# A change to a kernel

A Trainium2 kernel in raw Bass. Each change is traced through the code before it is run; then its result is given, and at the end why.

## The inputs

From the reference program:

~~~python
D_MODEL = 1024
BATCH = 1
SEQ = 256
DEPTH = 2
CHUNK = 64
EPS = 1e-6
ROPE_BASE = 10000.0
RET_HEADS = 4
RET_DIM = 128
RET_VDIM = 128
ATT_HEADS = 8
ATT_DIM = 64
ATT_LEFT_CHUNKS = 8
REL_CLIP = 128
REL_SIZE = CHUNK - 1 + REL_CLIP + 1
SB_HEADS = 16
SB_DIM = 64
SB_BLOCK = 128
N_EXPERTS = 16
N_GROUPS = 4
TOP_K = 2
D_EXPERT = 512
N_EVEN = (DEPTH + 1) // 2
N_ODD = DEPTH // 2
RET_W = RET_HEADS * RET_DIM
RET_VW = RET_HEADS * RET_VDIM
ATT_W = ATT_HEADS * ATT_DIM
EVEN_IN = 2 * RET_W + 2 * RET_VW + 3 * ATT_W
EVEN_MIX = RET_VW + ATT_W
EVEN_SPLITS = (RET_W, 2 * RET_W, 2 * RET_W + RET_VW, 2 * RET_W + 2 * RET_VW,
               2 * RET_W + 2 * RET_VW + ATT_W, 2 * RET_W + 2 * RET_VW + 2 * ATT_W)
SB_W = SB_HEADS * SB_DIM
ODD_IN = 3 * SB_W
HEAD_DIM = 64
N_A_LAYERS = DEPTH // 2
N_B_LAYERS = DEPTH - N_A_LAYERS
MEM_LEN = 256
MEM_HEADS = 4
MEM_W = MEM_HEADS * HEAD_DIM
RWKV_HEADS = (D_MODEL - MEM_W) // HEAD_DIM
RWKV_W = RWKV_HEADS * HEAD_DIM
BLOCK = 128
def setup_inputs(seed=0):
    out = dict(first_inputs(seed))
    for name, value in second_inputs(seed + 1).items():
        if name != "x":
            out[name + "_2"] = value
    return out
def setup_inputs(seed=0):
    import zlib
    import numpy as np
    out = dict(_drawn_inputs(seed))
    spreads = {}
    factors = {'att_q_norm_g': 8.0,
     'att_k_norm_g': 3.64,
     'ffn_pre_norm_2': 4.765,
     'mix_norm_2': 3.517,
     'ffn_post_norm_2': 5.769,
     'mem_norm_2': 8.0,
     'mem_q_norm_2': 8.0,
     'mem_k_norm_2': 8.0,
     'a_w_up_2': 5.368,
     'a_a0_2': 3.176,
     'a_kk_scale_2': 64.0,
     'a_k_a_2': 6.016,
     'a_lnx_g_2': 52.633,
     'a_lnx_b_2': 64.0,
     'b_q_norm_2': 8.0,
     'kv_norm_2': 22.355,
     'kv_k_norm_2': 21.697,
     'rel_bias_2': 17.36}
    for name, (base, spread) in spreads.items():
        noise = np.random.default_rng([zlib.crc32(name.encode()), seed]).standard_normal(out[name].shape)
        drawn = base * np.exp(spread * noise) if base else spread * noise
        out[name] = __import__('jax').numpy.asarray(drawn.astype(out[name].dtype))
    for name, factor in factors.items():
        out[name] = (out[name] * factor).astype(out[name].dtype)
    return out
~~~

## The kernel

This version passes the check below. Parts that the changes do not touch are left out, as marked.

~~~python
from contextlib import ExitStack
import math
import numpy as np
import concourse.bass as bass
from concourse import mybir
F32 = mybir.dt.float32
F32R = mybir.dt.float32r
BF16 = mybir.dt.bfloat16
U32 = mybir.dt.uint32
ALU = mybir.AluOpType
ACT = mybir.ActivationFunctionType
AX = mybir.AxisListType
P = 128
T = 256
NT = T // P
D = 1024
KD = D // P
EPS = 1e-6
LNX_EPS = 64e-5
NEG = -1e30
RAW = 3
PIECE = 2048
CHUNK = 64
EVEN_W = 3584
ODD_W = 3072
A_W = 2816
SHIFT_TILES = 20
NE = 16
DFF = 2816
HC = 256
MOE_CHUNKS = NE * 512 // HC
FFN_CHUNKS = DFF // HC
ADA_W = 6 * D
ADA_HALF = ADA_W // 2
# ... lines 35 to 40 stand in the diff
    i = np.arange(P)
    c = {}
    same = (i[:, None] // CHUNK) == (i[None, :] // CHUNK)
    jj, tt = i[:, None], i[None, :]
    lower = np.array([[float(j < e) for j in range(4)] for e in range(4)]).reshape(1, 16)
    keep = np.concatenate([
        np.eye(P), np.ones((P, P)), np.where(jj >= tt, -1.0, 0.0), -np.ones((P, P)),
        (jj <= tt) & same, same, (i < 64)[:, None], (i >= 64)[:, None], np.repeat(lower, P, 0)], 1).astype(f)
    lv = [((jj >> (l + 1)) == (tt >> (l + 1))) & (((jj >> l) & 1) == 0) & (((tt >> l) & 1) == 1)
          for l in range(6)]
    rw_masks = np.concatenate(lv[1:] + [lv[0], lv[0].T, (jj < tt) & same], 1).astype(f)
    tok = np.arange(T)
    dec = []
    for h in range(4):
        lg = np.log(1.0 - 2.0 ** (-5.0 - h))
        m = np.exp(lg * np.abs(tok[None, :] - tok[:, None])) * (128.0 ** -0.5)
        m = m * ((tok[:, None] // CHUNK) <= (tok[None, :] // CHUNK))
        dec.append(np.concatenate([m[:P], m[P:, P:]], 1))
    inv = (10000.0 ** (-np.arange(0, 128, 2, dtype=np.float32) / np.float32(128))).astype(f)
    ang = (tok.astype(f)[:, None] * inv[None, :]).astype(f)
    rope = np.concatenate([np.cos(ang).reshape(2, P, 64).transpose(1, 0, 2).reshape(P, 128),
                           np.sin(ang).reshape(2, P, 64).transpose(1, 0, 2).reshape(P, 128)], 1)
    am = np.where((tok[None, :] // CHUNK) <= (tok[:, None] // CHUNK), 0.0, NEG)
    even = np.concatenate([np.concatenate(dec, 1), rope, am[:P, :P][::-1], am[P:][::-1]], 1).astype(f)
# ... lines 65 to 83 left out
class Plan:
# ... lines 85 to 94 left out
    def add(self, kind, what, free):
# ... lines 96 to 104 left out
    def ada(self, row, third):
        self.ada_order.append((len(self.pieces), row, third))
        self.add("ada", ADA_PER_ROW * row + third, ("ada_used", len(self.ada_order)))
    def gemm(self, name, width, cols=256, between=()):
        g = dict(base=self.gemm_chunks, n=-(-width // 512), width=width, pieces=[], cols=cols, split=self.split)
        between = list(between)
        for o in range(0, width, cols):
            self.split += 1
            g["pieces"].append(len(self.pieces))
            self.add("gemm", (name, o), ("w_lo", self.split))
# ... lines 115 to 122 left out
    def swiglu(self, name, n):
# ... lines 124 to 130 left out
        for kind, c in order:
            self.split += 1
            self.add(kind, (name, c), ("w_lo", self.split))
        self.swi_chunks += n
def plan():
    p = Plan()
    for row in range(KD):
        p.ada(row, 0)
    p.gemm("even_in", EVEN_W, between=[(row, third) for row in range(KD) for third in (1, 2)])
# ... lines 140 to 160 left out
SPLITS = {"n_even": 4, "even_mix": 4, "n_moe0": 4, "n_odd": 4, "odd_mix": 4, "n_moe1": 4, "n_pre0": 4, "n_mem0": 4,
# ... lines 162 to 164 left out
SPLIT_OF = {"even_in": "n_even", "even_out": "even_mix", "odd_in": "n_odd", "odd_out": "odd_mix", "mem0": "n_mem0",
            "a_in": "n_mix0", "a_out": "a_mix", "kv": "n_kv", "mem1": "n_mem1", "b_q": "n_mix1", "b_out": "b_mix"}
HT, XN, PROJ, ROWS, WORK = 0, 2048, 4096, 11264, 15360
POOL = 24576
NORMS = ["n_even", "n_moe0", "n_odd", "n_moe1", "n_pre0", "n_mem0", "n_mix0", "n_post0", "n_kv", "n_pre1",
         "n_mem1", "n_mix1", "n_post1"]
JOB_BASE = {"att": 0, "mem0": 16, "mem1": 24, "dil": 32}
def build(nc, a, out):
    ctx = ExitStack()
    with ctx:
# ... lines 175 to 177 left out
        def sem(name):
            if name not in sems:
                sems[name] = ctx.enter_context(nc.semaphore(name))
            return sems[name]
        scratch_bias = nc.dram_tensor("bias_rows", [20, 512], F32, kind="Internal").ap()
# ... lines 183 to 185 left out
        h_hi = sb("h_hi", [P, KD, T], F32R)
        h_lo = sb("h_lo", [P, KD, T], F32R)
# ... lines 188 to 192 left out
        gcols = sb("gcols", [P, 13, KD])
        rcols = sb("rcols", [P, 50])
        omu = sb("omu", [P, SHIFT_TILES])
        mcols = sb("mcols", [P, 2, 4, KD])
        mgain = sb("mgain", [P, 4, KD])
        cact = sb("cact", [P, KD])
# ... lines 199 to 201 left out
        router_w = sb("router_w", [P, KD, NE])
        router_b = sb("router_b", [P, NE])
        psum = ctx.enter_context(nc.psum_tensor("psum", [P, 8, 512], F32))
        def bank(b, n=1):
            return psum[:, b, :] if n == 1 else psum[:, b:b + n, :].rearrange("p b n -> p (b n)")
        def view(off, *dims):
            n = int(np.prod(dims))
            v = pool[:, off:off + n]
            if len(dims) == 2:
                return v.rearrange("p (a b) -> p a b", a=dims[0])
            if len(dims) == 3:
                return v.rearrange("p (a b c) -> p a b c", a=dims[0], b=dims[1])
            return v
        off = 0
        K = {}
        for nm, w in (("ident", 128), ("ones", 128), ("neg_from", 128), ("neg_ones", 128), ("chunk_incl", 128),
                      ("head_ones", 128), ("head_cols", 2), ("lower", 16)):
# ... lines 219 to 221 left out
        hT = view(HT, KD, T)
# ... lines 223 to 247 left out
        NGAIN = {"n_even": mgain[:, 0, :], "n_moe0": mgain[:, 1, :], "n_odd": mgain[:, 2, :],
# ... lines 249 to 252 left out
        NSHIFT = {"n_even": mcols[:, 0, 0, :], "n_moe0": mcols[:, 0, 2, :], "n_odd": mcols[:, 1, 0, :],
                  "n_moe1": mcols[:, 1, 2, :]}
        XSEEN = {"n_even": 0, "n_moe0": 1, "n_odd": 2, "n_moe1": 3, "n_pre0": 4, "n_mem0": 0, "n_mix0": 5,
                 "n_post0": 6, "n_kv": 7, "n_pre1": 7, "n_mem1": 0, "n_mix1": 8, "n_post1": 9}
        proj_e = view(PROJ, NT, EVEN_W)
        decay_t = view(WORK, 4, 384)
        rope_c = view(WORK + 1536, NT, 64)
        rope_s = view(WORK + 1664, NT, 64)
        att_ban = view(WORK + 1792, 384)
        qk_t = view(WORK + 2176, 8, T)
        ret_s = view(WORK + 4224, 2, 384)
        att_p = view(WORK + 4992, 2, 768)
        att_pt = view(WORK + 6528, 768)
        anti = view(WORK + 7296, P)
        rot_a = view(WORK + 4992, 2, 512)
        rot_b = view(WORK + 6016, 2, 512)
# ... lines 269 to 271 left out
        qf = view(PROJ, KD, T)
        kf = view(PROJ + 2048, KD, T)
        v_o = view(PROJ + 4096, NT, D)
        SBW = WORK
# ... lines 276 to 280 left out
        comb_b = view(WORK, NE, T)
        hid = [view(WORK + 4096, 2, HC), view(WORK + 4608, 2, HC)]
        comb_t = view(WORK + 5120, T)[0:NE, :]
        ada1 = view(WORK + 6144, ADA_HALF)
        rt = view(WORK + 5376, 512)
# ... lines 286 to 288 left out
        mem_kv = view(WORK, NT, 512)
# ... lines 290 to 292 left out
        W = [view(WORK + 1536 * i, 6, T) for i in range(6)]
        Wf = [view(WORK + 1536 * i, 1536) for i in range(6)]
        Fr, Fk, Fv = F[:, 0:6, :], F[:, 6:12, :], F[:, 12:18, :]
        rw_reset = view(XN, T)
        v_tok, b_tok, k_tok = (view(WORK + 1536 * i, NT, 768) for i in range(3))
        TT = view(ROWS, 6, 4, P)
        U = view(WORK + 6144, NT, 768)
# ... lines 300 to 314 left out
        kd = view(WORK, NT, 768)
        q_d = view(PROJ + 3072, NT, D)
        qd_t = view(PROJ + 5120, 8, T)
        def bias_dil(g, h, t):
            o = WORK + 384 * (4 * g + h)
# ... lines 320 to 389 left out
        def _(sp):
# ... lines 391 to 403 left out
            def static_piece(n):
# ... lines 405 to 409 left out
                if kind == "ada":
                    src = a["ada_w"][0].rearrange("(p t) n -> p (t n)", t=KD)
# ... lines 412 to 427 left out
                else:
# ... lines 429 to 431 left out
                    load(n, src, 2 if kind == "down" else KD)
            ada_1 = a["ada_w"][1].rearrange("(p t) (h n) -> p t h n", t=KD, h=2)
            def ada_half(t, h, before):
                src = ada_1[:, t, h, :]
                sp.wait_ge(sem("ada_used"), ADA_PIECES + before)
                sp.dma_start(ada1, src).then_inc(sem("ada1_landed"), 16)
            def moe(name):
# ... lines 439 to 446 left out
                with sp.Fori(0, loops - 1) as i:
                    for q in range(4):
                        r = 2 + 3 * q
                        for j, (kind, e, half) in enumerate((("gate", 2 * i + 2 + (q + 1) // 2, (q + 1) % 2),
# ... lines 451 to 454 left out
                            load(first + r + j, src, 2 if kind == "down" else KD)
# ... lines 456 to 481 left out
        def _(pl):
            pl.dma_start(cact[:, :], a["c"].rearrange("a (p t) -> p (a t)", t=KD)).then_inc(sem("c_in"), 16)
            pl.dma_start(x[:, :, :], a["x"].rearrange("a (t p) d -> p (a t) d", p=P)).then_inc(sem("x_in"), 16)
            pl.dma_start(keep[:, :], a["c_keep"]).then_inc(sem("keep_in"), 16)
            pl.dma_start(gcols[:, :, :], a["gain_cols"].rearrange("p (n k) -> p n k", k=KD)).then_inc(sem("cols_in"), 16)
# ... lines 487 to 498 left out
            hot = view(WORK + 2176, 4, 512)
            pl.dma_start(hot[:, 0:2, :], a["c_hot_rel"].rearrange("(k p) n -> p k n", p=P)).then_inc(sem("hot_in"), 16)
            pl.dma_start(hot[0:32, 2, :], a["c_hot_t5"]).then_inc(sem("hot_in"), 16)
            pl.dma_start(hot[0:12, 3, :], a["c_ban"]).then_inc(sem("hot_in"), 16)
            pl.dma_start(view(WORK + 4224, 2, 8), a["rel_t"].rearrange("(k p) n -> p k n", p=P)).then_inc(sem("hot_in"), 16)
            pl.dma_start(view(WORK + 4240, 12)[0:32, :], a["rel_bias_2"]).then_inc(sem("hot_in"), 16)
            pl.dma_start(view(WORK, 2176), a["c_even"]).then_inc(sem("even_in"), 16)
            pl.wait_ge(sem("bias_rows"), 2)
            pl.dma_start(scratch_bias[0:8, :], view(WORK + 4256, 512)[0:8, :]).then_inc(sem("bias_out"), 16)
            pl.dma_start(scratch_bias[8:20, :], view(WORK + 4768, 512)[0:12, :]).then_inc(sem("bias_out"), 16)
# ... lines 509 to 521 left out
            for h in range(8):
                for t in range(NT):
                    b_ = bias_att(h, t)
                    pl.tensor_tensor(b_, b_, att_ban[:, 0:P] if t == 0 else att_ban[:, P:384], ALU.add)\
# ... lines 526 to 572 left out
        for nm, bl in TRS.items():
# ... lines 574 to 579 left out
        def _(pe):
            def transposes(nm, *ready):
                for r in ready:
                    pe.wait_ge(sem(r[0]), r[1])
                for i, (srcs, _) in enumerate(TRS[nm]):
                    B = TR_BASE[nm] + i
                    e = B - 4
                    if e >= 0:
                        pe.wait_ge(sem("tr_act" if e % 2 == 0 else "tr_dve"), e // 2 + 1)
                    for k, src in enumerate(srcs):
                        m = pe.transpose(bank(4 + B % 4)[:, P * k:P * k + P], src, ident)
                    m.then_inc(sem("tr_done"), 1)
            def transposed(nm):
                na, nd = tr_counts(nm)
                if na > 0:
                    pe.wait_ge(sem("tr_act"), na)
                if nd > 0:
                    pe.wait_ge(sem("tr_dve"), nd)
            def norm(nm):
                n = NORMS.index(nm)
                pe.wait_ge(sem("norm_xn"), 2 * (n + 1))
                for b in range(4):
                    for k in range(2):
                        for t in range(NT):
                            j = 2 * b + k
# ... lines 605 to 610 stand in the diff
                g = PL.gemms[nm]
                split = SPLIT_OF[nm]
                pe.wait_ge(sem("h_split_lo"), SPLIT_BASE[split] + SPLITS[split])
                for c in range(g["n"]):
                    G = g["base"] + c
                    kind = gemm_dst(nm, c)[0]
                    if G >= 4:
                        for e in EVAC[G - 4]:
                            pe.wait_ge(sem(e[0]), e[1])
                    pair, cols = 2 * (G % 4), g["cols"]
                    ks = PIECE // cols
                    for o in range(512 * c, min(512 * c + 512, g["width"]), cols):
                        n = g["split"] + o // cols
                        pe.wait_ge(sem("w_lo"), n + 1)
                        wh, wl = (w[:, n % 3, :].rearrange("p (k n) -> p k n", k=ks) for w in (w_hi, w_lo))
                        lo = o - 512 * c
                        for f in range(2):
                            fs = slice(P * f, P * f + P)
                            dst = bank(pair + lo // 256)[:, T * f:T * f + T] if kind in ("feat", "shift") else \
                                bank(pair + f)[:, lo:lo + cols]
                            for k in range(ks):
                                for q, (wt, ht) in enumerate(((wh, h_hi), (wh, h_lo), (wl, h_hi))):
                                    lhs, rhs = (wt[:, k, fs], ht[:, k, :]) if kind in ("feat", "shift") else \
                                        (ht[:, k, fs], wt[:, k, :])
                                    m = pe.matmul(dst, lhs, rhs, start=k == 0 and q == 0, stop=k == ks - 1 and q == 2)
                        m.then_inc(sem("w_used"), 1)
            def swiglu(nm):
                s = PL.swi[nm]
                G0, U0 = s["base"], s["split"]
                def zero_products(start):
                    for b in range(4):
                        m = pe.matmul(bank(b), zbf[:, :], spread, start=start, stop=not start, skip_group_check=True)
                    if not start:
                        m.then_inc(sem("sums_done"), 1)
                def gate_up(c, q, n, j, r):
                    pe.wait_ge(sem("w_lo"), U0 + n + 1)
                    pe.wait_ge(sem("silu_done" if j == 0 else "hid_ready"), max(G0 + c, 1) if isinstance(c, int) else G0 + c)
                    wh, wl = (w[:, (U0 + r) % 3, :].rearrange("p (k n) -> p k n", k=KD) for w in (w_hi, w_lo))
                    for f in range(2):
                        for k in range(KD):
# ... lines 651 to 653 left out
                            m = pe.matmul(o, wl[:, k, fs], h_hi[:, k, :], start=False, stop=k == KD - 1)
                    m.then_inc(sem("w_used"), 1)
                def down(c, q, n, r):
# ... lines 657 to 660 left out
                    for f in range(2):
                        for t in range(NT):
                            ts = slice(P * t, P * t + P)
                            for h in range(2):
                                o, hs = bank(2 * t + h), slice(512 * h, 512 * h + 512)
                                for lhs, rhs in ((hh, wh), (hh, wl), (hl, wh)):
                                    m = pe.matmul(o, lhs[:, f, ts], rhs[:, f, hs], start=False, stop=False,
                                                  skip_group_check=True)
# ... lines 669 to 685 left out
                last = s["n"] - 1
                down(last, last % 4, 3 * last + 2, 2)
# ... lines 688 to 724 left out
                                                 att_p[:, (j - 1) % 2, o:o + P], ident)
                                k += 1
                        m.then_inc(sem("att_pt"), 1)
            def modulation(layer, columns, rows):
                def sums(col, n):
                    third, o = col // PIECE, col % PIECE
                    return acc_0[third][:, o:o + n] if layer == 0 else acc[:, col:col + n]
                for j in columns:
                    for k in range(KD):
                        m = pe.matmul(bank(4)[:, KD * j + k:KD * j + k + 1], sums(D * (0, 1, 3, 4)[j] + P * k, P),
                                      K["ones"][:, 0:1], start=True, stop=True)
                m.then_inc(sem("mod_cols"), 1)
                for j in rows:
                    for h in range(2):
                        m = pe.matmul(bank(2 * j + h), K["ones"], sums(D * (2, 5)[j] + 512 * h, 512),
                                      start=True, stop=True)
                if rows:
                    m.then_inc(sem("mod_rows"), 1)
            pe.wait_ge(sem("keep_in"), 16)
            pe.wait_ge(sem("hot_in"), 80)
            hot = view(WORK + 2176, 4, 512)
            for k in range(2):
                m = pe.matmul(bank(6)[0:8, :], view(WORK + 4224, 2, 8)[:, k, :], hot[:, k, :], start=k == 0, stop=k == 1)
# ... lines 748 to 755 stand in the diff
            pe.wait_ge(sem("ada_used"), ADA_PIECES)
            for e in moved("even_in", 6) + moved("even_in", 5) + moved("even_in", 4) + moved("even_in", 3):
                pe.wait_ge(sem(e[0]), e[1])
            modulation(0, (2, 3), (0, 1))
            pe.wait_ge(sem("rotated"), 1)
            pe.wait_ge(sem("mod_moved"), 2)
            pe.wait_ge(sem("mod_rows_in"), 2)
            transposes("ret_qk")
            transposed("ret_qk")
            for h in range(5):
                if h < 4:
                    if h > 1:
                        pe.wait_ge(sem("ret_decayed"), h - 1)
                    o = bank(h % 2)
                    pe.matmul(o[:, 0:T], qk_t[:, 4 + h, 0:P], qk_t[:, h, :], start=True, stop=True)
                    pe.matmul(o[:, T:T + P], qk_t[:, 4 + h, P:T], qk_t[:, h, P:T], start=True, stop=True)\
                      .then_inc(sem("ret_scores"), 1)
                if h >= 1:
                    g = h - 1
                    pe.wait_ge(sem("ret_decayed"), g + 1)
                    if g > 1:
                        pe.wait_ge(sem("ret_moved"), g - 1)
                    o = bank(2 + g % 2)
# ... lines 779 to 790 left out
            def router(layer):
                pe.wait_ge(sem("x_new"), 1 + 2 * layer)
                for t in range(NT):
                    for k in range(KD):
                        m = pe.matmul(bank(4)[:, NE * t:NE * t + NE], hT[:, k, P * t:P * t + P], router_w[:, k, :],
                                      start=k == 0, stop=k == KD - 1)
# ... lines 797 to 803 left out
                    m = pe.matmul(bank(e // 2)[:, T * (e % 2):T * (e % 2) + T],
                                  bc(ident[0:NE, e:e + 1], [NE, P]), comb_t, start=True, stop=True)
                    if e % 2:
                        m.then_inc(sem("comb_ps"), 1)
                pe.wait_ge(sem("comb_act"), 4 * (layer + 1))
                pe.wait_ge(sem("comb_dve"), 4 * (layer + 1))
            norm("n_moe0")
            router(0)
            swiglu("moe0")
            pe.wait_ge(sem("ada_used"), ADA_PIECES + ADA_HALVES)
            pe.wait_ge(sem("x_new"), 2)
            modulation(1, (0, 1, 2, 3), (0, 1))
            norm("n_odd")
            gemm("odd_in")
            for e in moved("odd_in", 5):
                pe.wait_ge(sem(e[0]), e[1])
            for s_ in range(18):
                if s_ < 16:
                    h = s_
                    half = slice(64 * (h % 2), 64 * (h % 2) + 64)
                    kk, qq = kf[half, h // 2, :], qf[half, h // 2, :]
                    if h > 1:
                        pe.wait_ge(sem("sb_soft"), h - 1)
                    if h > 1:
# ... lines 828 to 836 stand in the diff
                        if not last:
                            m.then_inc(sem("sb_z"), 1)
                if 1 <= s_ <= 16:
                    h = s_ - 1
                    pe.wait_ge(sem("sb_masked"), h + 1)
                    o, sp_ = bank(2 + h % 2), sb_sp[h % 2]
                    pe.matmul(o[:, 0:P], K["neg_from"], sp_[:, 0:P], start=False, stop=False, skip_group_check=True)
                    pe.matmul(o[:, P:T], K["neg_from"], sp_[:, P:T], start=False, stop=False, skip_group_check=True)
                    pe.matmul(o[:, P:T], K["neg_ones"], sp_[:, T:T + P], start=False, stop=False,
                              skip_group_check=True)
                    pe.matmul(o[:, T:T + P], K["neg_from"], sp_[:, T:T + P], start=False, stop=True,
                              skip_group_check=True).then_inc(sem("sb_sums"), 1)
                if s_ >= 2:
                    h = s_ - 2
                    pe.wait_ge(sem("sb_weights"), h + 1)
                    if h > 1:
                        pe.wait_ge(sem("sb_out"), h - 1)
                    o, av = bank(4 + h % 2), sb_a[h % 2]
                    v = v_o[:, :, 64 * h:64 * h + 64]
                    pe.matmul(o[:, 0:64], av[:, 0:P], v[:, 0, :], start=True, stop=True)
                    pe.matmul(o[:, 64:128], av[:, P:T], v[:, 0, :], start=True, stop=False)
                    pe.matmul(o[:, 64:128], av[:, T:T + P], v[:, 1, :], start=False, stop=True)\
                      .then_inc(sem("sb_pv"), 1)
            transposes("odd_mix", ("sb_out", 16))
# ... lines 861 to 1028 left out
            gemm("b_out")
            norm("n_post1")
            swiglu("post1")
        @block.scalar
        def _(act):
            done = [0]
            def step(ins):
                done[0] += 1
                ins.then_inc(sem("act_step"), 1)
                act.wait_ge(sem("act_step"), done[0])
            def norm(nm):
                n = NORMS.index(nm)
                if nm == "n_even":
                    act.wait_ge(sem("x_in"), 16)
                elif nm == "n_mem0":
                    act.wait_ge(sem("mem_in"), 16)
                elif nm == "n_mem1":
                    act.wait_ge(sem("mem_in"), 32)
                if XSEEN[nm] > 0:
                    act.wait_ge(sem("x_new"), XSEEN[nm])
                if 2 * n > 0:
                    act.wait_ge(sem("norm_xn"), 2 * n)
                for t in range(NT):
                    act.activation(xn[:, t, :], NSRC[nm][:, t, :], ACT.Square, accum_out=ss[:, t:t + 1])\
# ... lines 1053 to 1058 stand in the diff
                    shift = NSHIFT[nm][:, j:j + 1] if nm in NSHIFT else 0.0
                    act.activation(hT[:, j, :], bank(b)[:, T * (j % 2):T * (j % 2) + T], ACT.Identity, bias=shift,
                                   scale=NGAIN[nm][:, j:j + 1]).then_inc(sem("norm_act"), 1)
            def gemm(nm):
                g = PL.gemms[nm]
                count = len(g["pieces"])
                for k in range(1, min(3, count)):
                    split_piece(nm, k, k)
                for c in range(g["n"]):
                    G = g["base"] + c
                    kind, dst = gemm_dst(nm, c)
                    if 2 * c + 3 < count:
                        split_piece(nm, 2 * c + 3, 2 * c + 3)
                    if not kind.startswith("resid"):
                        act.wait_ge(sem("w_used"), PL.done_at[G])
                    ps = bank(2 * (G % 4))
                    if kind == "copy":
                        d = dst[:, 0, :]
                        act.activation(d, ps[:, 0:d.shape[1]], ACT.Copy).then_inc(sem("ev_act"), 1)
                    elif kind == "feat":
                        act.activation(flat(dst[:, 0:2, :]), ps, ACT.Copy,
                                       scale=0.125 if c < 2 else 1.0).then_inc(sem("ev_act"), 1)
                    elif kind == "kv":
                        for lo, hi, d, o in KV_PARTS[c]:
# ... lines 1083 to 1148 left out
                    if j < len(jobs):
                        segs = job(*jobs[j])[0]
                        n = segs[0]["n"]
                        act.wait_ge(sem("att_logits"), J + 1)
                        if J > 1:
                            act.wait_ge(sem("att_pt"), J - 1)
                        src = bank(2 * (j % 2), 2).rearrange("p (s n) -> p s n", n=T)[:, 0:len(segs), 0:n]
                        dst = att_p[:, j % 2, :].rearrange("p (s n) -> p s n", n=T)[:, 0:len(segs), 0:n]
                        act.activation(dst, src, ACT.Exp, bias=nmax[:, j % 2:j % 2 + 1],
                                       accum_out=esum[:, j % 4:j % 4 + 1]).then_inc(sem("att_exp"), 1)
                    if j >= 1:
                        J1 = J - 1
                        nb = sum(len(sg["v"]) for sg in job(*jobs[j - 1])[0])
                        act.wait_ge(sem("att_pt"), J1 + 1)
                        if J1 > 0:
                            act.wait_ge(sem("att_pv"), J1)
                        act.activation(att_pt[:, 0:P * nb], bank(4, 2)[:, 0:P * nb], ACT.Copy)\
                           .then_inc(sem("att_pts"), 1)
            act.wait_ge(sem("cols_in"), 80)
            act.wait_ge(sem("keep_in"), 16)
            act.wait_ge(sem("c_in"), 16)
            act.activation(csilu[:, :], cact[:, :], ACT.Silu).then_inc(sem("silu_done"), 1)
            def modulation(layer):
                act.wait_ge(sem("mod_rows"), layer + 1)
                for j in range(2):
                    act.activation(grow[layer][j], bank(2 * j, 2), ACT.Copy).then_inc(sem("mod_rows_in"), 1)
            split_piece("even_in", 0, 0)
            norm("n_even")
            split_h("n_even")
            gemm("even_in")
            act.wait_ge(sem("ev_act"), 7)
            act.wait_ge(sem("ev_dve"), 7)
            act.activation(proj_e[:, :, 1536:2048], proj_e[:, :, 1536:2048], ACT.Silu).then_inc(sem("even_gate"), 1)
            modulation(0)
            transposes("ret_qk")
            for h in range(4):
                act.wait_ge(sem("ret_pv"), h + 1)
                act.activation(xn[:, :, P * h:P * h + P], bank(2 + h % 2)[:, 0:T].rearrange("p (t n) -> p t n", t=NT),
                               ACT.Copy).then_inc(sem("ret_moved"), 1)
            heads(0)
            heads(1)
            transposes("att_qk")
            attention("att")
            split_piece("even_out", 0, 0)
            transposes("even_mix")
            split_h("even_mix")
            gemm("even_out")
            def router(layer):
                act.wait_ge(sem("router_ps"), layer + 1)
                act.activation(rt_sc, bank(4)[:, 0:2 * NE], ACT.Sigmoid).then_inc(sem("router_sig"), 1)
                for b in range(0, 8, 2):
                    act.wait_ge(sem("comb_ps"), 8 * layer + b + 1)
                    act.activation(flat(comb_b[:, 2 * b:2 * b + 2, :]), bank(b), ACT.Copy).then_inc(sem("comb_act"), 1)
            split_piece("moe0", 0, 0)
# ... lines 1203 to 1207 left out
            modulation(1)
# ... lines 1209 to 1332 left out
            transposes("dil_q")
            attention("mem1")
            attention("dil")
            split_piece("b_out", 0, 0)
            transposes("b_mix")
            split_h("b_mix")
            gemm("b_out")
            split_piece("post1", 0, 0)
            norm("n_post1")
            split_h("n_post1")
            swiglu("post1")
        @block.vector
        def _(dve):
            done = [0]
            def step(ins):
                done[0] += 1
                ins.then_inc(sem("dve_step"), 1)
                dve.wait_ge(sem("dve_step"), done[0])
            def norm(nm):
                n = NORMS.index(nm)
                dve.wait_ge(sem("norm_ss"), 2 * (n + 1))
                step(dve.tensor_scalar(var, ss, 1.0 / D, EPS, ALU.mult, ALU.add))
                dve.reciprocal(var, var).then_inc(sem("norm_var"), 1)
                dve.wait_ge(sem("norm_rstd"), n + 1)
# ... lines 1357 to 1362 stand in the diff
                    if nm in NSHIFT:
                        m = dve.tensor_scalar(hT[:, j, :], bank(b)[:, T * (j % 2):T * (j % 2) + T], NGAIN[nm][:, j:j + 1],
                                              NSHIFT[nm][:, j:j + 1], ALU.mult, ALU.add)
                    else:
                        m = dve.tensor_scalar(hT[:, j, :], bank(b)[:, T * (j % 2):T * (j % 2) + T], NGAIN[nm][:, j:j + 1], None, ALU.mult)
                    m.then_inc(sem("norm_dve"), 1)
            def gemm(nm):
                g = PL.gemms[nm]
                count = len(g["pieces"])
                for k in range(1, min(3, count)):
                    split_piece(nm, k, k)
                for c in range(g["n"]):
                    G = g["base"] + c
                    kind, dst = gemm_dst(nm, c)
                    if 2 * c + 3 < count:
                        split_piece(nm, 2 * c + 3, 2 * c + 3)
                    dve.wait_ge(sem("w_used"), PL.done_at[G])
                    pair = 2 * (G % 4)
                    ps = bank(pair + 1)
                    if kind == "copy":
                        d = dst[:, 1, :]
                        dve.tensor_copy(d, ps[:, 0:d.shape[1]]).then_inc(sem("ev_dve"), 1)
                    elif kind == "feat":
                        dve.tensor_scalar(flat(dst[:, 2:4, :]), ps, 0.125 if c < 2 else 1.0, None, ALU.mult)\
# ... lines 1387 to 1391 left out
                    elif kind == "shift":
                        for f in range(4):
                            n = 4 * c + f
                            dve.wait_ge(sem("shift_mu"), n - n % 2 + 2)
                            m = dve.scalar_tensor_tensor(
                                out=F[:, n, :], in0=bank(pair + f // 2)[:, T * (f % 2):T * (f % 2) + T],
                                scalar=omu[:, n:n + 1], in1=sh_tmp[n % 4][:, 0:T], op0=ALU.mult, op1=ALU.add)
                            m.then_inc(sem("shift_mixed"), 1)
                    else:
                        cols = slice(512 * c, 512 * c + 512)
                        both = psum[:, pair:pair + 2, :]
                        if kind == "resid_g":
                            row = grow[dst[0]][0][:, cols].unsqueeze(1)
                            step(dve.tensor_tensor(xn[:, :, cols], both, bc(row, [P, NT, 512]), ALU.mult))
                            m = dve.tensor_tensor(x[:, :, cols], x[:, :, cols], xn[:, :, cols], ALU.add)
                        else:
                            m = dve.tensor_tensor(x[:, :, cols], x[:, :, cols], both, ALU.add)
# ... lines 1409 to 1420 left out
            def heads(n, parts, width, gains, scale=1.0):
                col = 0
                for v in parts:
                    H = v.shape[1]
                    sq = pool[:, XN:XN + H * width].rearrange("p (h d) -> p h d", h=H) if n > 1 else \
                        pool[:, WORK + 4992:WORK + 4992 + H * width].rearrange("p (h d) -> p h d", h=H)
                    step(dve.tensor_tensor(sq, v, v, ALU.mult))
                    m = dve.tensor_reduce(hss[:, col:col + H], sq, AX.X, ALU.add)
# ... lines 1429 to 1432 left out
                step(dve.tensor_scalar(hvar, hss, 1.0 / width, EPS, ALU.mult, ALU.add))
# ... lines 1434 to 1467 left out
            def split_piece(nm, r, n):
# ... lines 1469 to 1473 left out
                if nm == "even_in":
                    ada_piece(KD + n)
# ... lines 1476 to 1485 left out
            def swiglu(nm):
# ... lines 1487 to 1505 left out
                def ada_part(i, q):
                    dve.wait_ge(sem("ada1_landed"), 32 * i + 16 * q + 16)
                    half = acc[:, q * ADA_HALF:(q + 1) * ADA_HALF]
                    dve.scalar_tensor_tensor(out=half, in0=ada1, scalar=csilu[:, bass.ds(i, 1)], in1=half,
                                             op0=ALU.mult, op1=ALU.add).then_inc(sem("ada_used"), 1)
# ... lines 1511 to 1537 left out
                dve.wait_ge(sem("sums_done"), s["no"] + 1)
                for t in range(NT):
                    ps = bank(2 * t, 2)
                    if moe:
                        step(dve.tensor_tensor(xn[:, t, :], ps, grow[int(nm[-1])][1], ALU.mult))
                        m = dve.tensor_tensor(x[:, t, :], x[:, t, :], xn[:, t, :], ALU.add)
                    else:
                        m = dve.scalar_tensor_tensor(out=x[:, t, :], in0=ps, scalar=0.5, in1=x[:, t, :],
                                                     op0=ALU.mult, op1=ALU.add)
                    m.then_inc(sem("x_new" if t else "x_part"), 1)
            def mod_cols(layer, halves, n):
                dve.wait_ge(sem("mod_cols"), n)
                for j in halves:
                    m = dve.tensor_copy(mcols[:, layer, 2 * j:2 * j + 2].rearrange("p j k -> p (j k)"),
                                        bank(4)[:, 2 * KD * j:2 * KD * j + 2 * KD])
                step(m)
                for j in halves:
                    m = dve.scalar_tensor_tensor(out=mgain[:, 2 * layer + j, :], in0=mcols[:, layer, 1 + 2 * j, :],
                                                 scalar=1.0, in1=gcols[:, layer + 2 * j, :], op0=ALU.add, op1=ALU.mult)
                m.then_inc(sem("mod_moved"), 1)
            def ada_piece(n):
                no, row, third = PL.ada_order[n]
                dve.wait_ge(sem(f"landed{PL.pieces[no]['slot']}"), PL.pieces[no]["landed"])
                if row > 0:
# ... lines 1562 to 1579 stand in the diff
            split_h("n_even")
            gemm("even_in")
            for n in range(KD + 14, ADA_PIECES):
                ada_piece(n)
            dve.wait_ge(sem("ev_act"), 7)
            dve.wait_ge(sem("ev_dve"), 7)
            dve.wait_ge(sem("even_in"), 16)
            dve.wait_ge(sem("bias_out"), 32)
            for t in range(NT):
                v = proj_e[:, t, 0:1024].rearrange("p (h d) -> p h d", h=8)
                x1, x2 = v[:, :, 0:64], v[:, :, 64:128]
                co = bc(rope_c[:, t, :].unsqueeze(1), [P, 8, 64])
                si = bc(rope_s[:, t, :].unsqueeze(1), [P, 8, 64])
                r = [z.rearrange("p (h d) -> p h d", h=8) for z in (rot_a[:, 0, :], rot_a[:, 1, :],
                                                                    rot_b[:, 0, :], rot_b[:, 1, :])]
                dve.tensor_tensor(r[0], x1, co, ALU.mult)
                dve.tensor_tensor(r[1], x2, si, ALU.mult)
                dve.tensor_tensor(r[2], x1, si, ALU.mult)
                step(dve.tensor_tensor(r[3], x2, co, ALU.mult))
                dve.tensor_tensor(x1, r[0], r[1], ALU.subtract)
                step(dve.tensor_tensor(x2, r[2], r[3], ALU.add))
            dve.memset(tiny[:, 160:161], 0.0).then_inc(sem("rotated"), 1)
            mod_cols(0, (1,), 2)
            transposes("ret_qk")
            for h in range(4):
                dve.wait_ge(sem("ret_scores"), h + 1)
                if h > 1:
# ... lines 1607 to 1625 left out
            def router(layer):
# ... lines 1627 to 1630 left out
                step(dve.tensor_tensor(sel.rearrange("p (t e) -> p t e", t=NT), rt_sc.rearrange("p (t e) -> p t e", t=NT),
                                       bc(router_b[:, :].unsqueeze(1), [P, NT, NE]), ALU.add))
                def ranks(v, groups, out_):
# ... lines 1634 to 1644 left out
                    step(dve.tensor_tensor(cmp_[:, 0:n], cmp_[:, 0:n], eq[:, 0:n], ALU.add))
                    step(dve.tensor_reduce(out_, cmp_[:, 0:n].rearrange("p (g j) -> p g j", j=4), AX.X, ALU.add))
# ... lines 1647 to 1649 left out
                step(dve.tensor_reduce(gs, sel.rearrange("p (g e) -> p g e", e=4), AX.X, ALU.add))
# ... lines 1651 to 1655 left out
                step(dve.tensor_reduce(tot, pick.rearrange("p (t e) -> p t e", t=NT), AX.X, ALU.add))
# ... lines 1657 to 1670 left out
            mod_cols(1, (0, 1), 3)
# ... lines 1672 to 1677 left out
            for s_ in range(18):
                if s_ < 16:
# ... lines 1680 to 1683 left out
                    dve.scalar_tensor_tensor(out=sb_sp[h % 2], in0=bank(h % 2)[:, 0:384], scalar=0.0, in1=sb_abs[h % 2],
                                             op0=ALU.max, op1=ALU.add).then_inc(sem("sb_soft"), 1)
# ... lines 1686 to 1753 left out
            for i in range(6):
                m = dve.tensor_tensor_scan(W[2][:, i, :], rw_reset, W[0][:, i, :], 0.0, ALU.mult, ALU.add)
# ... lines 1756 to 1762 left out
            for i in range(6):
                m = dve.tensor_scalar(W[4][:, i, :], W[1][:, i, :], -1.0, rcols[:, 38 + i:39 + i], ALU.add, ALU.mult)
            step(m)
            step(dve.scalar_tensor_tensor(out=flat(Fk), in0=Wf[4], scalar=1.0, in1=flat(Fk), op0=ALU.add, op1=ALU.mult))
# ... lines 1767 to 1832 left out
            for c in range(4):
# ... lines 1834 to 1837 left out
                dve.tensor_tensor(Z, bank(0, 2)[:, 0:768], U[:, t, :], ALU.add).then_inc(sem("rw_z"), 1)
# ... lines 1839 to 1843 left out
                for e in range(2):
# ... lines 1845 to 1847 left out
                    m = dve.tensor_tensor(st, st, new, ALU.add)
# ... lines 1849 to 1855 left out
            for i in range(7):
# ... lines 1857 to 1865 left out
                if i >= 1:
# ... lines 1867 to 1869 left out
                    for e in range(2):
                        o = P * (i - 1) + 64 * e
                        m = dve.tensor_tensor(y_r[:, :, o:o + 64], y_r[:, :, o:o + 64], src[:, e, :, 64 * e:64 * e + 64],
                                              ALU.add)
# ... lines 1874 to 1877 left out
            for t in range(NT):
                m = dve.tensor_reduce(hss[:, 12 * t:12 * t + 12], ys[t], AX.X, ALU.add)
# ... lines 1880 to 1887 left out
            for t in range(NT):
                m = dve.tensor_reduce(hss[:, 12 * t:12 * t + 12], ys[t], AX.X, ALU.add)
            step(m)
            step(dve.tensor_scalar(hvar[:, 0:24], hss[:, 0:24], 1.0 / 64, LNX_EPS, ALU.mult, ALU.add))
# ... lines 1892 to 1896 left out
            for o, op in ((1536, ALU.mult), (2304, ALU.add)):
# ... lines 1898 to 1904 left out
            step(dve.tensor_tensor(y_r, y_r, yc, ALU.add))
# ... lines 1906 to 1988 left out
~~~

## The check

Each version is built for the chip and then run in the instruction-level simulator with its race detector on. The run must end, and the outputs must be finite and agree with the reference within bounds. A version can fail by a data race, a semaphore race, a deadlock, NaN or inf, wrong values, a read of memory that it has not written, or a refusal by the build. The simulator fills memory that was never written with NaN and refuses most reads of bytes that still belong to an earlier tile.

## Change 1, to the kernel above

~~~diff
--- before.py
+++ after.py
@@ -35,6 +35,7 @@
 ADA_PIECES = KD * ADA_W // PIECE
 ADA_PER_ROW = ADA_W // PIECE
 ADA_HALVES = 2 * KD
+EARLY = 3
 DECAY = math.exp(-0.5)
 def constants():
     f = np.float32
@@ -605,6 +606,9 @@
                             m = pe.transpose(bank(b)[:, T * k + P * t:T * k + P * t + P],
                                              xn[:, t, P * j:P * j + P], ident)
                     m.then_inc(sem("norm_T"), 1)
+                if nm == "n_even":
+                    pe.wait_ge(sem("ada_used"), KD)
+                    modulation(0, (0, 1), ())
                 pe.wait_ge(sem("norm_act"), 4 * (n + 1))
                 pe.wait_ge(sem("norm_dve"), 4 * (n + 1))
             def gemm(nm):
@@ -748,8 +752,6 @@
             m.then_inc(sem("bias_ps"), 1)
             pe.matmul(bank(7)[0:12, :], view(WORK + 4240, 12)[0:32, :], hot[0:32, 2, :], start=True, stop=True)\
               .then_inc(sem("bias_ps"), 1)
-            pe.wait_ge(sem("ada_used"), KD)
-            modulation(0, (0, 1), ())
             norm("n_even")
             pe.wait_ge(sem("mod_moved"), 1)
             gemm("even_in")
@@ -828,9 +830,7 @@
                         pe.wait_ge(sem("sb_exp"), h - 1)
                     for bk in (h % 2, 2 + h % 2):
                         last = bk >= 2
-                        pe.matmul(bank(bk)[:, 0:P], kk[:, 0:P], qq[:, 0:P], start=True, stop=not last,
-                                  skip_group_check=True)
-                        pe.matmul(bank(bk)[:, P:T], kk[:, 0:P], qq[:, P:T], start=not last, stop=not last,
+                        pe.matmul(bank(bk)[:, 0:T], kk[:, 0:P], qq[:, 0:T], start=True, stop=not last,
                                   skip_group_check=True)
                         m = pe.matmul(bank(bk)[:, T:T + P], kk[:, P:T], qq[:, P:T], start=not last, stop=not last,
                                       skip_group_check=True)
@@ -1053,6 +1053,8 @@
                        .then_inc(sem("norm_ss"), 1)
                 act.wait_ge(sem("norm_var"), n + 1)
                 act.activation(rstd, var, ACT.Sqrt).then_inc(sem("norm_rstd"), 1)
+                if nm == "n_even":
+                    act.wait_ge(sem("mod_moved"), 1)
                 for j in (0, 1, 4, 5):
                     b = j // 2
                     act.wait_ge(sem("norm_T"), 4 * n + b + 1)
@@ -1357,6 +1359,8 @@
                 for t in range(NT):
                     dve.tensor_scalar(xn[:, t, :], NSRC[nm][:, t, :], rstd[:, t:t + 1], None, ALU.mult)\
                        .then_inc(sem("norm_xn"), 1)
+                if nm == "n_even":
+                    shift_and_scale()
                 for j in (2, 3, 6, 7):
                     b = j // 2
                     dve.wait_ge(sem("norm_T"), 4 * n + b + 1)
@@ -1562,18 +1566,21 @@
                     dve.wait_ge(sem("ada_used"), n if third == 0 else n - 1)
                 dve.scalar_tensor_tensor(out=acc_0[third], in0=piece(no), scalar=csilu[:, row:row + 1], in1=acc_0[third],
                                          op0=ALU.mult, op1=ALU.add).then_inc(sem("ada_used"), 1)
-            dve.wait_ge(sem("bias_ps"), 2)
-            dve.wait_ge(sem("hot_in"), 80)
-            dve.tensor_copy(view(WORK + 4256, 512)[0:8, :], bank(6)[0:8, :]).then_inc(sem("bias_rows"), 1)
-            dve.tensor_tensor(view(WORK + 4768, 512)[0:12, :], bank(7)[0:12, :], view(WORK + 2176, 4, 512)[0:12, 3, :],
-                              ALU.add).then_inc(sem("bias_rows"), 1)
             dve.wait_ge(sem("cols_in"), 80)
             dve.tensor_scalar(omu[:, :], rcols[:, 0:SHIFT_TILES], -1.0, 1.0, ALU.mult, ALU.add).then_inc(sem("hid_ready"), 1)
             dve.wait_ge(sem("silu_done"), 1)
             dve.wait_ge(sem("ada_b_in"), 48)
-            for n in range(KD):
+            for n in range(EARLY):
                 ada_piece(n)
-            mod_cols(0, (0,), 1)
+            def shift_and_scale():
+                for n in range(EARLY, KD):
+                    ada_piece(n)
+                dve.wait_ge(sem("bias_ps"), 2)
+                dve.wait_ge(sem("hot_in"), 80)
+                dve.tensor_copy(view(WORK + 4256, 512)[0:8, :], bank(6)[0:8, :]).then_inc(sem("bias_rows"), 1)
+                dve.tensor_tensor(view(WORK + 4768, 512)[0:12, :], bank(7)[0:12, :], view(WORK + 2176, 4, 512)[0:12, 3, :],
+                                  ALU.add).then_inc(sem("bias_rows"), 1)
+                mod_cols(0, (0,), 1)
             dve.wait_ge(sem("keep_in"), 16)
             split_piece("even_in", 0, 0)
             norm("n_even")
~~~

### Trace

1. Hunks in order.
 - `EARLY = 3`: a new constant.
 - PE `norm`: for `n_even`, after the `norm_T` transposes into banks 0 to 3, it waits `ada_used >= KD` and runs `modulation(0, (0, 1), ())` (bank 4, columns 0 to 15; increments `mod_cols`).
 - PE main: the same two lines are removed from before `norm("n_even")`.
 - PE odd layer: two matmuls on columns 0:128 and 128:256 of `bank(bk)` become one on 0:256.
 - ACT `norm`: `wait_ge(mod_moved, 1)` for `n_even`, before the `hT` writes.
 - DVE `norm`: `shift_and_scale()` between the `xn` writes and the `hT` writes.
 - DVE main: only `ada_piece(0..2)` run early. Pieces 3 to 7, the bias rows (banks 6, 7) and `mod_cols(0, (0,), 1)` move into `shift_and_scale`. `split_piece("even_in", 0, 0)` stays before `norm`.

2. PE `norm`. Is `modulation` defined when called? `def modulation` stands before the main `norm("n_even")` call, so the name resolves. Does bank 4 clash? The transposes use banks 0 to 3 and the bias matmuls banks 6 and 7. The next gemm on bank 4 comes after `pe.wait_ge(sem("mod_moved"), 1)`, which still follows `norm`. DVE's read of bank 4 follows `mod_cols >= 1`. The bank use closes.

3. Cycle between PE, ACT and DVE inside `norm`? PE needs `norm_xn = 2`, and DVE gives that before `shift_and_scale`. PE then needs `ada_used >= 8`, DVE needs `mod_cols >= 1`, and ACT needs `mod_moved >= 1`. PE waits for `norm_act` and `norm_dve` only after the modulation. Taken alone, this part has no cycle.

4. Odd-layer matmul. For `bk = h % 2` the flags become start on 0:256, then start on 256:384. A second `start` clears written-bits but not data, and those columns of that bank receive no further accumulation in the printed lines. For `bk = 2 + h % 2`, start on 0:256 clears the whole bank's bits. 256:384 with `start=False` then overwrites on clear bits, and the later `neg_from` matmuls add on set bits. This is the first-matmul rule of the Trainium skill's PSUM page. The shapes are legal: 64 contraction rows, 128 stationary columns, 256 moving columns, 384 fp32 within one bank. Both halves used the same stationary `kk[:, 0:P]`, so the values are unchanged.

5. ACT. The new wait covers `mgain` and `mcols` for columns j = 0, 1, 4, 5. `mod_moved` first reaches 1 from the `mgain` write, whose input `mcols` is ordered by `step(m)`. This closes for ACT.

6. DVE reads of `mgain` in `norm`. `mod_cols` ends with the `scalar_tensor_tensor` into `mgain` and `m.then_inc(sem("mod_moved"), 1)`, with no wait by DVE. The next DVE lines are `dve.wait_ge(sem("norm_T"), 4 * n + b + 1)`, here `norm_T >= 2`, and a `tensor_scalar` with scalar `NGAIN[nm][:, j:j + 1]`, which is `mgain[:, 0, j]`. PE increments `norm_T` before the modulation, so that wait says nothing about `mgain`. Formerly `step(...)` at the head of `norm` stood between write and read. The Trainium skill's VectorE page states that a same-engine read-after-write is not made safe by the drain, and that a `[P,1]` scalar operand is read stale. This is an unordered read, if execution reaches it.

7. Order of pieces on DVE. Plan: `for row in range(KD): p.ada(row, 0)` puts ada pieces at indices 0 to 7. `p.gemm("even_in", ...)` then adds the first weight piece and the interleaved ada pieces, so `ada_order[8]` has a piece number of at least 8. DVE order is now: `ada_piece(0)`, `(1)`, `(2)`, `split_piece("even_in", 0, 0)`, `norm`, and inside it `ada_piece(3..7)`. `split_piece` contains `if nm == "even_in": ada_piece(KD + n)`, which with n = 0 is `ada_piece(8)`. So DVE asks for piece 8 or later before consuming pieces 3 to 7.

8. Can that piece land? `ada_piece` does `dve.wait_ge(sem(f"landed{PL.pieces[no]['slot']}"), PL.pieces[no]["landed"])`. The staging ring is `RAW = 3`, and each piece carries a release, for ada `("ada_used", len(self.ada_order))`, that is `ada_used >= n + 1` for piece n. The bodies of `Plan.add` and `load` are left out, so slot n % 3 is taken from `RAW = 3`, the `slot` field and the release argument. By hand:
 - Pieces 0, 1, 2 fill slots 0, 1, 2; `ada_used` goes 1, 2, 3.
 - Pieces 3, 4, 5 go into slots 0, 1, 2 once `ada_used` is 1, 2, 3.
 - Piece 6 needs slot 0 back from piece 3: `ada_used >= 4`.
 - Piece 7 needs 5. Piece 8, the first `even_in` weights, needs slot 2 back from piece 5: `ada_used >= 6`.
 `ada_used` stays at 3, because its next increment on DVE is behind `split_piece`, whose ada part needs a piece no earlier than 8.

9. Could something else raise `ada_used` or let SP pass? The printed increments of `ada_used` are in `ada_piece` and, much later, in `ada_part`, both on DVE. SP issues its loads in program order, so it sits at piece 6. ACT's `split_piece("even_in", 0, 0)` also concerns weights that have not landed. PE waits for `norm_xn >= 2`, which DVE signals only after `split_piece`. Every participant is blocked: DVE on the landing of piece 8 or 9, SP on `ada_used >= 4`.

10. Were the ring deep enough, a further fault would follow. `ada_used` would read 4 after pieces 0, 1, 2, 8, so `ada_piece(4)` with its wait `ada_used >= 4` would not be ordered after piece 3 on `acc_0[0]`. PE's `ada_used >= 8` would also be met before piece 7 is added. Both are races on `acc_0[0]`.

11. Bias rows. They moved later on DVE; `bias_rows` still reaches 2 after `bias_ps` and `hot_in`, so their own order is intact.

12. Weighing. The stall of steps 7 to 9 holds on every schedule and stops DVE before `norm("n_even")`. The `mgain` race of step 6 and the `acc_0` races of step 10 lie behind it and would be met only if the staging ring held nine or more pieces. The forecast is a hang early in the kernel: DVE waits for a weight or ada piece that cannot be loaded until DVE consumes pieces 3 to 5.

Verdict before the run: it deadlocks (chance of passing: 3 in 100).

### Result

The version deadlocked.

~~~text
DeadlockException: Deadlock detected!
simulate(): machine quiescent with 53 timeline(s) still parked — deadlock:
  core 0 I-12261: parked on SemWait { wait: SyncWait { sync_type: semaphore, id: 102, ant_name: Some("landed2"), wait_mode: sem_ge_imm, wait_value: Some(48), wait_reg: None }, receive_overhead_ns: 8 }
  core 0 I-14352: parked on SemWait { wait: SyncWait { sync_type: semaphore, id: 212, ant_name: Some("w_split_hi"), wait_mode: sem_ge_imm, wait_value: Some(1), wait_reg: None }, receive_overhead_ns: 7 }
[cut]
~~~

## Trying a fix

Steps 7 to 9 found it: `landed2` at 48 is slot 2's third load, piece 8; `w_split_hi` at 1 is likely DVE awaiting ACT's split. The message is cut. Both first splits must follow `norm`, since DVE needs ACT's `norm_ss`; step 6's `mgain` read needs a wait.

~~~diff
--- before.py
+++ after.py
@@ -1175,6 +1175,6 @@
                 for j in range(2):
                     act.activation(grow[layer][j], bank(2 * j, 2), ACT.Copy).then_inc(sem("mod_rows_in"), 1)
+            norm("n_even")
             split_piece("even_in", 0, 0)
-            norm("n_even")
             split_h("n_even")
             gemm("even_in")
@@ -1582,7 +1582,8 @@
                                   ALU.add).then_inc(sem("bias_rows"), 1)
                 mod_cols(0, (0,), 1)
+                dve.wait_ge(sem("mod_moved"), 1)
             dve.wait_ge(sem("keep_in"), 16)
+            norm("n_even")
             split_piece("even_in", 0, 0)
-            norm("n_even")
             split_h("n_even")
             gemm("even_in")
~~~

Pieces 3 to 7 are now consumed before either engine asks for piece 8, and `ada_used` counts in plan order again, which also removes step 10's races. ACT reaches `norm_ss` without a weight piece, and the new `mod_moved` wait orders the `mgain` write before DVE's reads. The risk left is in omitted bodies: `split_piece` or `split_h` may rely on the old order, or a Pool load may stand behind the later `bias_rows`. That seems unlikely. Chance of passing: 85 in 100.

The patched version passed the check.

The pass confirms that the order in the patched version runs free of the cycle; it was not run on a chip. The patch cures the fault and keeps the change; it gives up splitting the first weight piece ahead of `norm`. "Both first splits must follow `norm`" is too strong: DVE's could stand inside it, after `mod_cols`, and ACT's after its `norm_rstd` line, for which DVE waits before it consumes pieces 3 to 7. The `mod_moved` wait was not tested alone, and the reading of `w_split_hi` rests on left-out lines.

## Why change 1 failed

The rule, from the code: the draining of piece n − `RAW`, or of any earlier piece, must not stand behind a wait for piece n. Before the change, `for n in range(KD): ada_piece(n)` ahead of the split kept it. A chip would hang too: these are real semaphore waits, and the Trainium skill's hang page lists unsatisfiable waits as a cause.

The trace in hindsight. Steps 7 to 9 decided it, although the bodies of `Plan.add`, `load` and most of `split_piece` are left out; the count in the message fits three slots. False: step 12, "only if the staging ring held nine or more pieces": with pieces 0 to 2 consumed, piece 8 loads in a six-slot ring (8 − 6 = 2), and `ada_piece(8)`, whose piece is 9 if it directly follows the first weight piece, in a seven-slot ring (9 − 7 = 2). Step 9, "DVE on the landing of piece 8 or 9", is likely wrong: the parked `w_split_hi` wait fits DVE, and `landed2` fits ACT; the forecast in step 12 repeats it. Step 6's unordered read was not reached by the failing run, and the patched version closes it with `dve.wait_ge(sem("mod_moved"), 1)`. Step 10's counting faults, not run, vanish there too, since pieces 3 to 7 again precede `ada_piece(8)`. The passing run supports step 4's merged matmul in the simulator.

To carry over. When consumption of ring pieces is moved later, check on every engine that no wait for a piece a full ring or more later now precedes it, counting slots and releases in load order.
